# A change to a kernel

A Trainium2 kernel in raw Bass for eight cores. Each change is traced through the code before it is run; then its result is given, and at the end why.

## The inputs

From the reference program:

~~~python
D_MODEL = 1024
BATCH = 16
SEQ = 4096
DEPTH = 1
GRID_W = 64
CTX_LEN = 256
POOL_WIDTH = 512
POOL_WINDOWS = (2, 4, 8, 16)
POOL_GROUPS = len(POOL_WINDOWS)
POOL_GC = POOL_WIDTH // POOL_GROUPS
N_HEADS = 16
N_KV_HEADS = 4
GROUP = N_HEADS // N_KV_HEADS
HEAD_DIM = 64
ATTN_WIDTH = N_HEADS * HEAD_DIM
KV_WIDTH = N_KV_HEADS * HEAD_DIM
WINDOW = 128
Q_BLOCK = 128
ROPE_BASE = 10000.0
ROPE_AXIS_DIM = HEAD_DIM // 2
EPS = 1e-6
NEG_INF = -1e30
SPLITS = (POOL_WIDTH, POOL_WIDTH, ATTN_WIDTH, KV_WIDTH, KV_WIDTH, ATTN_WIDTH, 2 * D_MODEL)
IN_WIDTH = POOL_WIDTH * 2 + ATTN_WIDTH * 2 + KV_WIDTH * 2 + 2 * D_MODEL
K_OFF = 2 * POOL_WIDTH + ATTN_WIDTH
V_OFF = K_OFF + KV_WIDTH
kernel_name = "hybrid_pool_window_gqa_dit_block"
def setup_inputs(seed: int = 0) -> dict:
    key = jax.random.key(seed)
    ks = jax.random.split(key, 16)
    f32 = jnp.float32
    nrm = lambda k, shp, s: jax.random.normal(k, shp, f32) * s
    return {
        "x": nrm(ks[0], (BATCH, SEQ, D_MODEL), 1.0),
        "c": nrm(ks[1], (BATCH, D_MODEL), 1.0),
        "ctx": nrm(ks[2], (BATCH, CTX_LEN, D_MODEL), 1.0),
        "c_ctx": nrm(ks[3], (D_MODEL,), 1.0),
        "w_mod": nrm(ks[4], (DEPTH, D_MODEL, 3 * D_MODEL), 0.5 * D_MODEL ** -0.5),
        "b_mod": nrm(ks[5], (DEPTH, 3 * D_MODEL), 0.02),
        "norm_pre_g": 1.0 + nrm(ks[6], (DEPTH, D_MODEL), 0.05),
        "norm_post_g": 1.0 + nrm(ks[7], (DEPTH, D_MODEL), 0.05),
        "w_in": nrm(ks[8], (DEPTH, D_MODEL, IN_WIDTH), D_MODEL ** -0.5),
        "pool_w": nrm(ks[9], (DEPTH, POOL_GROUPS, POOL_GC, POOL_GC), POOL_GC ** -0.5),
        "pool_scale": 0.5 + nrm(ks[10], (DEPTH, POOL_WIDTH), 0.1),
        "sink": nrm(ks[11], (DEPTH, N_HEADS), 0.5),
        "w_branch_a": nrm(ks[12], (DEPTH, POOL_WIDTH, D_MODEL), POOL_WIDTH ** -0.5),
        "w_branch_b": nrm(ks[13], (DEPTH, ATTN_WIDTH, D_MODEL), ATTN_WIDTH ** -0.5),
        "w_out": nrm(ks[14], (DEPTH, D_MODEL, D_MODEL), D_MODEL ** -0.5),
    }
~~~

## The kernel

This version passes the check below. Parts that the changes do not touch are left out, as marked.

~~~python
import numpy as np
from contextlib import ExitStack
import concourse.bass as bass
import concourse.mybir as mybir
from concourse.ap import AP
from concourse.bass_utils import run_bass_kernel_spmd
F32 = mybir.dt.float32
BF16 = mybir.dt.bfloat16
AF = mybir.ActivationFunctionType
ALU = mybir.AluOpType
D = 1024
NCORES = 8
BPC = 2
CTX = 256
EPS = 1e-6
BIG = 3.0e38
NWB = 11
POOL_WINDOWS = (2, 4, 8, 16)
ENGINES = ("pe", "act", "dve", "pool", "sp")
class Buf:
    __slots__ = ("name", "last_w", "readers", "excl", "touch")
    def __init__(self, name, excl=False):
        self.name = name
        self.last_w = None
        self.readers = []
        self.touch = 0
        self.excl = excl
class Tracker:
    def __init__(self):
        self.ops = {e: [] for e in ENGINES}
        self.count = {}
        self.known = {e: {} for e in ENGINES}
        self.snap = {}
        self.opn = 0
    def _need(self, eng, ev, waits):
# ... lines 36 to 42 left out
        if val > self.count.get(key, 0):
            raise RuntimeError(f"pending event {ev} needed by {eng}")
        waits[key] = max(waits.get(key, 0), val)
    def _apply_waits(self, eng, waits):
        kn = self.known[eng]
        for key, val in waits.items():
# ... lines 49 to 51 left out
            if sn:
                for k2, v2 in sn.items():
                    if kn.get(k2, 0) < v2:
                        kn[k2] = v2
    def emit(self, eng, fn, reads=(), writes=(), inc=True, dma_sem=None):
        waits = {}
        self.opn += 1
# ... lines 59 to 87 left out
        for b in writes:
            b.last_w = ev
            b.readers = []
        self.ops[eng].append((sorted(waits.items()), fn, incspec))
        return ev
    def barrier(self):
        allv = dict(self.count)
        for eng in ENGINES:
# ... lines 96 to 102 left out
            if waits:
                self.ops[eng].append((sorted(waits.items()), None, None))
    def final_wait(self, eng, keys):
        waits = {k: self.count[k] for k in keys if self.count.get(k, 0) > 0}
        self._apply_waits(eng, waits)
        self.ops[eng].append((sorted(waits.items()), None, None))
    def replay_engine(self, eng, eobj, sems):
        for waits, fn, incspec in self.ops[eng]:
            for key, val in waits:
                eobj.wait_ge(sems[key], val)
            if fn is None:
                continue
            ins = fn(eobj)
            if incspec is not None:
                ins.then_inc(sems[incspec[0]], incspec[1])
def rope_tables(L):
    nt = L // 128
    t = np.arange(L)
    freqs = (10000.0 ** (-np.arange(16, dtype=np.float64) / 16.0)).astype(np.float32)
    out = np.zeros((128, 2, L), np.float64)
    for a, pos in enumerate((t // 64, t % 64)):
        ang = (freqs[:, None] * pos.astype(np.float32)[None, :]).astype(np.float32).astype(np.float64)
        for g in range(4):
            out[32 * g + 16 * a:32 * g + 16 * a + 16, 0] = np.cos(ang)
            out[32 * g + 16 * a:32 * g + 16 * a + 16, 1] = np.sin(ang)
    return np.ascontiguousarray(out.reshape(128, 2, nt, 128).transpose(2, 0, 1, 3).reshape(nt, 128, 256).astype(np.float32))
def edge_tables():
    out = np.ones((2, 4, 8), np.float64)
    for g, w in enumerate(POOL_WINDOWS):
        h = w // 2
        for c in range(8):
            if c < h:
                out[0, g, c] = w / (c + h)
            back = 8 - c
            if back < h:
                out[1, g, c] = w / (back + h)
    return np.ascontiguousarray(np.broadcast_to(out.reshape(1, 64), (128, 64)).astype(np.float32))
def mask_tables():
    kk = np.arange(128)[:, None]
    qq = np.arange(128)[None, :]
    m = np.zeros((128, 2, 128), np.float32)
    m[:, 0, :] = np.where(qq <= kk, BIG, 0.0)
    m[:, 1, :] = np.where(kk <= qq, BIG, 0.0)
    return m.reshape(128, 256)
def build_program(L, STOP=0):
    NT = L // 128
    nc = bass.Bass("TRN2", target_bir_lowering=False, dynamic_dma_scratch_size=2048)
    def din(name, shape):
        return nc.dram_tensor(name, list(shape), F32, kind="ExternalInput").ap()
    x_d = din("x", [BPC, L, D])
    ctx_d = din("ctx", [BPC, CTX, D])
    cT_d = din("cT", [128, 32])
    win_d = din("w_in", [NWB, 128, 4096])
    wa_d = din("w_a", [128, 4096])
    wb_d = din("w_b", [128, 8192])
    wout_d = din("w_o", [128, 8192])
    poolw_d = din("pool_w", [128, 512])
    wmod_d = din("w_mod", [6, 128, 4096])
    bmodT_d = din("b_modT", [128, 24])
# ... lines 162 to 165 left out
    sink_d = din("sink", [1, 16])
    rope_d = din("rope", [NT, 128, 256])
    wxa_d = din("w_xaT", [128, 4096])
    edge_d = din("edge", [128, 64])
    mask_d = din("mask", [128, 256])
    y_d = nc.dram_tensor("y", [BPC, L, D], F32, kind="ExternalOutput").ap()
    ggs_d = nc.dram_tensor("gg_scr", [BPC, D], F32, kind="ExternalOutput").ap()
    tr = Tracker()
    E = tr.emit
    es = ExitStack()
    semkeys = list(ENGINES)
    def pstep(t):
        return t[:].ap[0][0]
    def view(t, off, dims):
        a = t[:]
        return AP(a.tensor, a.offset + off, [[a.ap[0][0], 128]] + [list(d) for d in dims])
    def pview(t, p0, pn, off, dims):
        a = t[p0:p0 + pn]
        return AP(a.tensor, a.offset + off, [[a.ap[0][0], pn]] + [list(d) for d in dims])
    with es:
        def view2(t):
            a = t[:].bitcast(BF16)
            return AP(a.tensor, a.offset, [list(a.ap[0]), [1024, 8], [1, 1024]])
        def sb(name, shape, dt, stack=es):
            return stack.enter_context(nc.sbuf_tensor("s_" + name, list(shape), dt))
        W = sb("W", [128, NWB, 8, 512], BF16)
        Wa = sb("Wa", [128, 4, D], BF16)
        wmf = [sb(f"wmf{i}", [128, 8, 512], F32) for i in range(2)]
        Wb, Wo = [view2(t) for t in wmf]
        ident = sb("ident", [128, 128], BF16)
        ident4 = sb("ident4", [4, 4], F32)
        edge = sb("edge", [128, 2, 4, 8], F32)
        maskb = sb("maskb", [128, 2, 128], BF16)
        mh = sb("mh", [128, 1], F32)
        gs = sb("gs", [128, 32], F32)
        sh = sb("sh", [128, 32], F32)
        gg = sb("gg", [128, D], F32)
        esink = sb("esink", [128, 16], F32)
        NR = 4
        NH = 4
        NS = 4
        kTc = [sb(f"kTc{i}", [128, 2, CTX], BF16) for i in range(2)]
        vc = [sb(f"vc{i}", [128, 2, 4, 66], BF16) for i in range(2)]
        xs_ = [sb(f"xt{i}", [128, D], F32) for i in range(2)]
        xr = sb("xr", [128, D], F32)
        ropet = sb("ropet", [128, 2, 128], F32)
        xsb = sb("xsb", [128, D], BF16)
        hT = [sb(f"hT{i}", [128, 8, 128], BF16) for i in range(NH)]
        qT = [sb(f"qT{i}", [128, 2, 4, 128], BF16) for i in range(2)]
        scr = [sb(f"scr{i}", [128, 512], F32) for i in range(NS)]
        ub = sb("ub", [128, 512], F32)
        kT = [sb(f"kT{i}", [128, 2, 128], BF16) for i in range(NR)]
        Vr = [sb(f"Vr{i}", [128, 4, 66], BF16) for i in range(NR)]
        XW = NR * 128 + 16
        xp = sb("xp", [128, 4, XW], BF16)
        sA = sb("sA", [128, 4, 142], F32)
        sB = sb("sB", [128, 3, 140], F32)
        ttmp = sb("ttmp", [128, 512], BF16)
        Gb = sb("Gb", [128, D], BF16)
        Ga = sb("Ga", [128, 512], BF16)
        Tm = [sb(f"Tm{i}", [128, 512], BF16) for i in range(2)]
        PT = sb("PT", [128, 5, 4, 512], BF16)
        ya = sb("ya", [128, 512], BF16)
        yb = sb("yb", [128, D], BF16)
        hTc = AP(yb[:].tensor, yb[:].offset, [list(yb[:].ap[0]), [128, 8], [1, 128]])
        ybT = sb("ybT", [128, 8, 128], BF16)
        mg = sb("mg", [128, D], BF16)
        mgT = sb("mgT", [128, 8, 128], BF16)
        small = sb("small", [128, 48], F32)
        NPB = 8
        pbank = [es.enter_context(nc.psum_tensor(f"pb{i}", [128, 512], F32)) for i in range(NPB)]
        pbuf = [Buf(f"pb{i}", excl=True) for i in range(NPB)]
        def _lru(bufs):
            i = min(range(len(bufs)), key=lambda j: bufs[j].touch)
            tr.opn += 1
            bufs[i].touch = tr.opn
            return i
        def next_bank():
            i = _lru(pbuf)
            return pbank[i], pbuf[i]
        B = {}
        def bf(name):
            if name not in B:
                B[name] = Buf(name)
            return B[name]
        dma_sems = []
        def dsem(name):
            if name not in dma_sems:
                dma_sems.append(name)
            return name
        E("pool", lambda e: e.memset(mh[:], -0.5), writes=[bf("mh")])
        def ld(dst_ap, src_ap, bname):
            s_ = dsem("d_" + bname)
            E("sp", lambda e: e.dma_start(out=dst_ap, in_=src_ap), writes=[bf(bname)], dma_sem=s_)
        tmp_off = [0]
        def early(n):
            a = tmp_off[0]
            tmp_off[0] += n
            return xr[:, a:a + n]
# ... lines 265 to 270 left out
        EARLY = [bf(n) for n in ("sinkb", "cT", "sc", "mT", "bmodT", "gpreT", "grow0")]
        def make_ident(t, n, nm):
            E("pool", lambda e: e.memset(t[:], 0.0), writes=[bf(nm)])
            E("pool", lambda e: e.affine_select(out=t[:], in_=t[:], pattern=[[-1, n]], compare_op=ALU.not_equal,
                                                fill=1.0, base=0, channel_multiplier=1),
              reads=[bf(nm)], writes=[bf(nm)])
        make_ident(ident4, 4, "ident4")
        make_ident(ident, 128, "ident")
        def f32_blocks(t, off):
            a = t[:].bitcast(F32)
            return AP(a.tensor, a.offset + off, [list(a.ap[0]), [1, 4096]])
        def f32_at(t, off, k, n):
            a = t[:].bitcast(F32)
            return AP(a.tensor, a.offset + off + k * 512, [list(a.ap[0]), [1, n]])
        wm_home = {0: (wmf[0], None), 1: (wmf[1], None), 2: (W, 7), 3: (W, 9), 4: (wmf[0], None), 5: (wmf[1], None)}
        def wm_bufs(blk):
            return [bf(f"wmf{blk % 2}")] if wm_home[blk][1] is None else [bf(f"W{wm_home[blk][1] + i}") for i in range(2)]
        def wm_rhs(blk, k):
            t, b0 = wm_home[blk]
            return t[:, k, :] if b0 is None else f32_at(t, b0 * 2048, k, 512)
        def load_wmod(blk, q):
            t, b0 = wm_home[blk]
            dst = view(t, 0, [[1, 4096]]) if b0 is None else f32_blocks(t, b0 * 2048)
            E(q, lambda e: e.dma_start(out=dst, in_=wmod_d[blk]), writes=wm_bufs(blk), dma_sem=dsem(f"d_wm{blk}"))
        def load_cast(dst, src, bname, reads=(), also=()):
            E("pool", lambda e: e.dma_start(out=dst, in_=src), reads=reads, writes=[bf(bname)] + list(also), dma_sem=dsem("d_c" + bname))
        def load_w(blk, reads=()):
            load_cast(view(W, blk * 4096, [[1, 4096]]), win_d[blk], f"W{blk}", reads=reads)
        def flat2(t):
            a = t[:].bitcast(BF16)
            return AP(a.tensor, a.offset, [list(a.ap[0]), [1, 8192]])
        def mod_mm(blk):
            pg, pgb = next_bank()
            for k in range(8):
                E("pe", lambda e, k=k: e.matmul(out=pg[0:4, :], lhsT=sc[:, k * 4:(k + 1) * 4], rhs=wm_rhs(blk, k),
                                                start=(k == 0), stop=(k == 7)),
                  reads=wm_bufs(blk) + [bf("sc")], writes=[pgb], inc=(k == 7))
            return pg, pgb
        def mod_row(blk, pg, pgb):
            mr, mrb = scr[blk % 2][0:4, :], bf(f"scr{blk % 2}")
            E("dve", lambda e: e.tensor_copy(out=mr, in_=pg[0:4, :]), reads=[pgb], writes=[mrb])
# ... lines 312 to 339 left out
        def mod_end():
            E("dve", lambda e: e.tensor_copy(out=sh[:], in_=mT[:, 0:32]), reads=[bf("mT")], writes=[bf("sh")])
            E("dve", lambda e: e.scalar_tensor_tensor(out=view(gs, 0, [[4, 8], [1, 4]]), in0=view(mT, 32, [[4, 8], [1, 4]]), scalar=1.0,
                                                      in1=view(gpreT, 0, [[1, 8], [0, 4]]), op0=ALU.add, op1=ALU.mult),
              reads=[bf("mT"), bf("gpreT")], writes=[bf("gs")])
            E("dve", lambda e: e.tensor_scalar_mul(out=gs[:], in0=gs[:], scalar1=32.0), reads=[bf("gs")], writes=[bf("gs")])
        def weights_a():
            load_w(0, reads=[bf("W7")])
            load_cast(view(PT, 0, [[1, 4096]]), wxa_d, "wxaT")
            load_w(2)
            load_w(3)
        def weights_b():
            load_wmod(4, "pool")
            load_wmod(5, "pool")
            load_w(4)
            load_w(5)
            load_w(6)
            load_cast(view(maskb, 0, [[1, 256]]), mask_d, "maskb")
        def weights_c():
            load_w(7)
            load_cast(view(Wa, 0, [[1, 4096]]), wa_d, "Wa", also=[bf("st2"), bf("st3")])
            load_w(8)
        def weights_d():
            load_cast(flat2(wmf[0]), wb_d, "wmf0")
            load_w(9)
            load_w(10)
            load_cast(flat2(wmf[1]), wout_d, "wmf1")
        def load_gg(b):
            E("sp", lambda e: e.dma_start(out=gg[:], in_=ggs_d[b:b + 1, :].partition_broadcast(128)),
              reads=[bf("ggs0"), bf("ggs1")], writes=[bf("gg")], dma_sem=dsem("d_gg"))
        TT = BPC * NT
# ... lines 371 to 373 left out
        def next_scr():
            j = scr_n[0] % NS
            scr_n[0] += 1
            return scr[j], bf(f"scr{j}")
        def make_wp():
            for g in range(4):
                E("dve", lambda e, g=g: e.scalar_tensor_tensor(out=mg[:, g * 128:(g + 1) * 128], in0=scr[3][:, g * 128:(g + 1) * 128],
                                                               scalar=-1.0 / POOL_WINDOWS[g], in1=scr[2][:, g * 128:(g + 1) * 128],
                                                               op0=ALU.mult, op1=ALU.mult),
                  reads=[bf("scr2"), bf("scr3")], writes=[bf("Wp")])
        def fold_pool():
            for k in range(8):
                pb, pbb = next_bank()
                for g in range(4):
                    E("pe", lambda e, k=k, g=g, pb=pb: e.matmul(out=pb[:, g * 128:(g + 1) * 128], lhsT=view(PT, g * 1024 + k * 128, [[1, 128]]),
                                                                rhs=mg[:, g * 128:(g + 1) * 128], start=True, stop=True),
                      reads=[bf("wxaT"), bf("Wp")], writes=[pbb], inc=(g == 3))
                if k % 2 == 0:
                    E("act", lambda e, k=k, pb=pb: e.activation(out=W[:, 1, k, :], in_=pb[:, :], func=AF.Copy), reads=[pbb], writes=[bf("W1")])
                else:
                    E("dve", lambda e, k=k, pb=pb: e.tensor_copy(out=W[:, 1, k, :], in_=pb[:, :]), reads=[pbb], writes=[bf("W1b")])
        for j in range(NR):
            E("pool", lambda e, j=j: e.memset(Vr[j][:, :, 64:66], 1.0), writes=[bf(f"Vr{j}")])
        for j in range(BPC):
            E("pool", lambda e, j=j: e.memset(vc[j % 2][:, :, :, 64:66], 1.0), writes=[bf(f"vc{j % 2}_0"), bf(f"vc{j % 2}_1")])
        loads_n = [0]
        norms_n = [0]
        def load_item(kind, j):
            slot = loads_n[0] % 2
            loads_n[0] += 1
            src = ctx_d[j // 2, (j % 2) * 128:(j % 2 + 1) * 128, :] if kind == "ctx" else x_d[j // NT, (j % NT) * 128:(j % NT + 1) * 128, :]
            E("sp", lambda e: e.dma_start(out=xs_[slot][:], in_=src), writes=[bf(f"xt{slot}")], dma_sem=dsem(f"d_x{slot}"))
        def load_rope(t):
            E("sp", lambda e: e.dma_start(out=view(ropet, 0, [[1, 256]]), in_=rope_d[t % NT]), writes=[bf("ropet")], dma_sem=dsem("d_rope"))
        def norm_src():
            slot = norms_n[0] % 2
            return xs_[slot][:], bf(f"xt{slot}")
        def norm_sq(src=None):
            xt, xb = src or norm_src()
            E("act", lambda e: e.activation(out=xsb[:], in_=xt, func=AF.Square, accum_out=small[:, 0:1]),
              reads=[xb], writes=[bf("xsb"), bf("ss")])
        def norm_rs():
            E("dve", lambda e: e.tensor_scalar_add(out=small[:, 1:2], in0=small[:, 0:1], scalar1=c_eps1), reads=[bf("ss")], writes=[bf("ssb")])
            E("pool", lambda e: e.tensor_tensor(out=small[:, 2:3], in0=small[:, 1:2], in1=mh[:], op=ALU.pow),
              reads=[bf("ssb"), bf("mh")], writes=[bf("rstd")])
        def norm_sc(src=None):
            xt, xb = src or norm_src()
            if src is None:
                norms_n[0] += 1
            E("act", lambda e: e.activation(out=xsb[:], in_=xt, func=AF.Copy, scale=small[:, 2:3]),
              reads=[xb, bf("rstd")], writes=[bf("xsb")])
        def norm_front(src=None):
            norm_sq(src)
            norm_rs()
            norm_sc(src)
        STAGE = [(PT, 2048, "st0"), (PT, 3072, "st1"), (Wa, 0, "st2"), (Wa, 1024, "st3")]
        def staged(i):
            t, off, nm = STAGE[i]
            a = t[:].bitcast(F32)
            return AP(a.tensor, a.offset + off, [list(a.ap[0]), [1, D]]), bf(nm)
        def load_staged(i, src, reads=()):
            dst, b_ = staged(i)
            E("sp", lambda e: e.dma_start(out=dst, in_=src), reads=reads, writes=[b_], dma_sem=dsem(f"d_st{i}"))
        def yb_bufs(k):
            return [bf(f"yb{k // 2}_{2 * (k % 2) + r}") for r in range(2)]
        FRONT = 3
        ALL_YB = [b for k in range(8) for b in yb_bufs(k)]
        def turn(dst, src, rd, wr, sem):
            E("sp", lambda e: e.dma_start(out=dst, in_=src, transpose=True), reads=rd, writes=wr, dma_sem=dsem(sem))
        def turn_pe(src, rds, ks=range(8)):
            pb, pbb = next_bank()
            tp = pb[:].bitcast(BF16)
            for k in ks:
                E("pe", lambda e, k=k: e.transpose(out=tp[:, k * 128:(k + 1) * 128], in_=src[:, k * 128:(k + 1) * 128], identity=ident[:]),
                  reads=rds[k] + [bf("ident")], writes=[pbb], inc=(k == ks[-1]))
            return tp, pbb
        def norm_mod(dst, nm, j, src=None, srcb=None, also=False, ks=range(8)):
            for k in ks:
                E("dve", lambda e, k=k: e.tensor_scalar(out=dst[:, k, :], in0=(dst[:, k, :] if src is None else src[:, k * 128:(k + 1) * 128]),
                                                        scalar1=gs[:, k * 4 + j:k * 4 + j + 1], scalar2=sh[:, k * 4 + j:k * 4 + j + 1],
                                                        op0=ALU.mult, op1=ALU.add),
                  reads=[bf(f"{nm}_{k}") if src is None else srcb, bf("gs"), bf("sh")], writes=[bf(f"{nm}_{k}")] + (also(k) if also else []))
        def turn_lat(t):
            if t > FRONT:
                turn(hT[t % NH][:], xsb[:], [bf("xsb")], [bf(f"hT{t % NH}_{k}") for k in range(8)], f"d_thT{t % NH}")
# ... lines 459 to 466 left out
        CT = [(hTc, "hTc"), (ybT[:], "ybTc")]
        def ct_also(j, k=None):
            if j:
                return [bf("ybT")]
            return ALL_YB if k is None else yb_bufs(k)
        def turn_front(dst, names, also=()):
            tp, tpb = turn_pe(xsb, [[bf("xsb")]] * 8)
            flat = AP(dst.tensor, dst.offset, [list(dst.ap[0]), [1, D]])
            E("act", lambda e: e.activation(out=flat, in_=tp, func=AF.Copy), reads=[tpb], writes=[bf(n) for n in names] + list(also))
        def turn_ctx(j):
            h, hn = CT[j]
            turn_front(h, [f"{hn}_{k}" for k in range(8)], ct_also(j))
        def mod_ctx(j):
            h, hn = CT[j]
            norm_mod(h, hn, 2, also=lambda k: ct_also(j, k))
        def tok_cols(pb, pbb, h, hn, wblk, c0, n, last=True, also=()):
            for k in range(8):
                E("pe", lambda e, k=k: e.matmul(out=pb[:, c0:c0 + n], lhsT=h[:, k, :], rhs=W[:, wblk, k, c0:c0 + n],
                                                start=(k == 0), stop=(k == 7)),
                  reads=[bf(f"{hn}_{k}"), bf(f"W{wblk}")] + list(also), writes=[pbb], inc=(k == 7 and last))
        def feat_cols(pb, pbb, h, hn, wblk, nch=4, last=True, also=()):
            for c in range(nch):
                for k in range(8):
                    E("pe", lambda e, c=c, k=k: e.matmul(out=pb[:, c * 128:(c + 1) * 128], lhsT=W[:, wblk, k, c * 128:(c + 1) * 128], rhs=h[:, k, :],
                                                         start=(k == 0), stop=(k == 7)),
                      reads=[bf(f"{hn}_{k}"), bf(f"W{wblk}")] + list(also), writes=[pbb], inc=(k == 7 and c == nch - 1 and last))
        def tok_block(t, wblk):
            pb, pbb = next_bank()
            tok_cols(pb, pbb, hT[t % NH], f"hT{t % NH}", wblk, 0, 512)
            return pb, pbb
        def feat_block(t, wblk, also=()):
            pb, pbb = next_bank()
            feat_cols(pb, pbb, hT[t % NH], f"hT{t % NH}", wblk, also=also)
            return pb, pbb
        def kv_mm(h, hn, also=()):
            pb, pbb = next_bank()
            feat_cols(pb, pbb, h, hn, 0, nch=2, last=False)
            tok_cols(pb, pbb, h, hn, 0, 256, 256, also=also)
            return pb, pbb
        def P_kv(t):
            pb, pbb = kv_mm(hT[t % NH], f"hT{t % NH}")
            r = t % NR
            rp, rpb = ropet, bf("ropet")
            E("act", lambda e: e.activation(out=Vr[r][:, :, 0:64], in_=view(pb, 256, [[64, 4], [1, 64]]), func=AF.Copy),
              reads=[pbb], writes=[bf(f"Vr{r}")])
            s, sb_ = next_scr()
            E("dve", lambda e: e.tensor_tensor(out=view(s, 0, [[128, 2], [1, 128]]), in0=view(pb, 0, [[128, 2], [1, 128]]),
                                               in1=view(rp, 0, [[0, 2], [1, 128]]), op=ALU.mult), reads=[pbb, rpb], writes=[sb_])
            E("dve", lambda e: e.tensor_tensor(out=view(s, 256, [[128, 2], [1, 128]]), in0=view(pb, 128, [[-128, 2], [1, 128]]),
                                               in1=view(rp, 128, [[0, 2], [1, 128]]), op=ALU.mult), reads=[pbb, rpb], writes=[sb_])
            for x in range(2):
                E("pool", lambda e, x=x: e.tensor_tensor(out=kT[r][:, x, :], in0=s[:, x * 128:(x + 1) * 128], in1=s[:, 256 + x * 128:384 + x * 128],
                                                         op=(ALU.subtract if x == 0 else ALU.add)), reads=[sb_], writes=[bf(f"kT{r}")])
        def ctx_kv(b, j):
            h, hn = CT[j]
            pb, pbb = kv_mm(h, hn, also=ct_also(j))
            E("act", lambda e: e.activation(out=vc[b % 2][:, j, :, 0:64], in_=view(pb, 256, [[64, 4], [1, 64]]), func=AF.Copy),
              reads=[pbb], writes=[bf(f"vc{b % 2}_{j}")])
            E("act", lambda e: e.activation(out=kTc[b % 2][:, :, j * 128:(j + 1) * 128], in_=view(pb, 0, [[128, 2], [1, 128]]), func=AF.Copy),
              reads=[pbb], writes=[bf(f"kTc{b % 2}_{j}")])
        def xpv(off, g0, ng, n):
            return view(xp, g0 * XW + off, [[XW, ng], [1, n]])
        def P_xa(t):
            pb, pbb = feat_block(t, 1, also=[bf("W1b")])
            r = t % NR
            E("act", lambda e: e.activation(out=xpv(8 + r * 128, 0, 4, 128), in_=view(pb, 0, [[128, 4], [1, 128]]), func=AF.Copy),
              reads=[pbb], writes=[bf(f"xp{r}")])
            if r == NR - 1 and (t + 1) % NT:
                E("pool", lambda e: e.tensor_copy(out=xpv(0, 0, 4, 8), in_=xpv(NR * 128, 0, 4, 8)), reads=[bf(f"xp{r}")], writes=[bf("xpl")])
            if r == 0:
                if t % NT:
                    E("pool", lambda e: e.tensor_copy(out=xpv(8 + NR * 128, 0, 4, 8), in_=xpv(8, 0, 4, 8)), reads=[bf("xp0")], writes=[bf("xpr")])
                else:
                    E("pool", lambda e: e.memset(xpv(0, 0, 4, 8), 0.0), writes=[bf("xpl")])
        def P_q(t):
            q = qT[t % 2]
            rp, rpb = ropet, bf("ropet")
            def mul(pbx, pbxb, cs):
                s, sb_ = next_scr()
                E("dve", lambda e: e.tensor_tensor(out=view(s, 0, [[128, 4], [1, 128]]), in0=view(pbx, 0, [[128, 4], [1, 128]]),
                                                   in1=view(rp, cs * 128, [[0, 4], [1, 128]]), op=ALU.mult), reads=[pbxb, rpb], writes=[sb_])
                return s, sb_
            def comb(x, a, b_, op):
                E("pool", lambda e: e.tensor_tensor(out=view(q, x * 512, [[1, 512]]), in0=a[0][:], in1=b_[0][:], op=op),
                  reads=[a[1], b_[1]], writes=[bf(f"qT{t % 2}_{x}")])
# ... lines 552 to 560 left out
            yield
        def gb(t, nb):
            pb, pbb = tok_block(t, 4 + nb)
            E("act", lambda e: e.activation(out=ttmp[:], in_=pb[:, :], func=AF.Tanh, scale=0.5), reads=[pbb], writes=[bf("ttmp")])
            E("dve", lambda e: e.scalar_tensor_tensor(out=Gb[:, nb * 512:(nb + 1) * 512], in0=ttmp[:], scalar=1.0, in1=pb[:, :],
                                                      op0=ALU.add, op1=ALU.mult),
              reads=[bf("ttmp"), pbb], writes=[bf(f"Gb{nb}")])
        def ga(t):
            pb, pbb = feat_block(t, 6)
            E("act", lambda e: e.activation(out=ttmp[:], in_=pb[:, :], func=AF.Tanh, scale=0.5), reads=[pbb], writes=[bf("ttmp")])
            E("dve", lambda e: e.scalar_tensor_tensor(out=Ga[:], in0=ttmp[:], scalar=1.0, in1=pb[:, :], op0=ALU.add, op1=ALU.mult),
              reads=[bf("ttmp"), pbb], writes=[bf("Ga")])
        def pool1(t):
# ... lines 574 to 579 left out
            def av(g0, ng, off, n):
                return view(sA, g0 * 142 + off, [[142, ng], [1, n]])
            def bv(g0, ng, off, n):
                return view(sB, (g0 - 1) * 140 + off, [[140, ng], [1, n]])
            def add(out, x, y, reads, writes):
                E("pool", lambda e: e.tensor_tensor(out=out, in0=x, in1=y, op=ALU.add), reads=reads, writes=writes)
            add(av(0, 4, 0, 142), xpv(o - 8, 0, 4, 142), xpv(o - 7, 0, 4, 142), rd, [a])
            add(bv(1, 3, 0, 140), av(1, 3, 0, 140), av(1, 3, 2, 140), [a], [b_])
            add(av(2, 2, 0, 136), bv(2, 2, 0, 136), bv(2, 2, 4, 136), [b_], [a])
            add(bv(3, 1, 0, 128), av(3, 1, 0, 128), av(3, 1, 8, 128), [a], [b_])
            res = [(av(0, 1, 7, 128), a), (bv(1, 1, 6, 128), b_), (av(2, 1, 4, 128), a), (bv(3, 1, 0, 128), b_)]
            if i == 0 or i == NT - 1:
                sd = 0 if i == 0 else 1
                c0 = 0 if i == 0 else 120
                offs = [av(0, 1, 7 + c0, 8), bv(1, 1, 6 + c0, 8), av(2, 1, 4 + c0, 8), bv(3, 1, c0, 8)]
                for g in range(4):
                    E("pool", lambda e, g=g, v=offs[g]: e.tensor_tensor(out=v, in0=v, in1=view(edge, (sd * 4 + g) * 8, [[8, 1], [1, 8]]), op=ALU.mult),
                      reads=[res[g][1], bf("edge")], writes=[res[g][1]])
            return res
        def pool2(t, res):
            r = t % NR
            for g in range(4):
                E("dve", lambda e, g=g: e.scalar_tensor_tensor(out=view(ya, g * 128, [[128, 1], [1, 128]]), in0=xpv(8 + r * 128, g, 1, 128),
                                                               scalar=float(POOL_WINDOWS[g]), in1=res[g][0], op0=ALU.mult, op1=ALU.subtract),
                  reads=[bf(f"xp{r}"), res[g][1]], writes=[bf(f"ya{g}")] + ([bf("ya")] if g == 0 else []))
            E("dve", lambda e: e.tensor_tensor(out=ya[:], in0=ya[:], in1=Ga[:], op=ALU.mult),
              reads=[bf(f"ya{g}") for g in range(4)] + [bf("Ga")], writes=[bf("ya")] + [bf(f"ya{g}") for g in range(4)])
        def blocks_of(t):
            i = t % NT
            out = []
            if i > 0:
                out.append(("lat", (t - 1) % NR, 0))
            out.append(("lat", t % NR, None))
            if i < NT - 1:
                out.append(("lat", (t + 1) % NR, 1))
            out += [("ctx", 0, None), ("ctx", 1, None)]
            return out
        def visit(t, jb):
            kind, idx, mk = blocks_of(t)[jb]
            b = (t // NT) % 2
            q = qT[t % 2]
            banks = [next_bank() for g in range(4)]
            for x in range(2):
                for g in range(4):
                    if kind == "lat":
                        lk, kb = pview(kT[idx], 32 * g, 32, x * 128, [[1, 128]]), bf(f"kT{idx}")
                    else:
                        lk, kb = pview(kTc[b], 32 * g, 32, x * CTX + idx * 128, [[1, 128]]), bf(f"kTc{b}_{idx}")
                    rq = pview(q, 32 * g, 32, x * 512, [[1, 512]])
                    E("pe", lambda e, lk=lk, rq=rq, g=g, x=x: e.matmul(out=banks[g][0][:, :], lhsT=lk, rhs=rq, start=(x == 0), stop=(x == 1)),
                      reads=[kb, bf(f"qT{t % 2}_{x}")], writes=[banks[g][1]], inc=(x == 1))
            for g in range(4):
                E("act", lambda e, g=g: e.activation(out=PT[:, jb, g, :], in_=banks[g][0][:, :], func=AF.Exp, scale=0.125),
                  reads=[banks[g][1]], writes=[bf(f"PT{jb}_{g}")] + ([bf(f"st{jb - 2}")] if t == 0 and jb in (2, 3) else []))
        def mask(t, jb):
            mk = blocks_of(t)[jb][2]
            if mk is None:
                return
            for hh in range(2):
                v = view(PT, (jb * 4 + 2 * hh) * 512, [[128, 8], [1, 128]])
                bs = [bf(f"PT{jb}_{2 * hh}"), bf(f"PT{jb}_{2 * hh + 1}")]
                E("dve", lambda e, v=v: e.tensor_tensor(out=v, in0=v, in1=view(maskb, mk * 128, [[0, 8], [1, 128]]), op=ALU.min),
                  reads=bs + [bf("maskb")], writes=bs)
        def pv(t, g):
            bl = blocks_of(t)
            b = (t // NT) % 2
            ob, obb = next_bank()
            for r in range(4):
                for jb, (kind, idx, mk) in enumerate(bl):
                    if kind == "lat":
                        rv, vb_ = pview(Vr[idx], 0, 128, g * 66, [[1, 65]]), bf(f"Vr{idx}")
                    else:
                        rv, vb_ = pview(vc[b], 0, 128, (idx * 4 + g) * 66, [[1, 65]]), bf(f"vc{b}_{idx}")
                    E("pe", lambda e, r=r, jb=jb, rv=rv: e.matmul(out=ob[:, r * 128:r * 128 + 65], lhsT=PT[:, jb, g, r * 128:(r + 1) * 128], rhs=rv,
                                                                 start=(jb == 0), stop=(jb == len(bl) - 1)),
                      reads=[bf(f"PT{jb}_{g}"), vb_], writes=[obb], inc=(r == 3 and jb == len(bl) - 1))
            dn, rc = 8 + 4 * g, 24 + 4 * g
            E("dve", lambda e: e.tensor_tensor(out=small[:, dn:dn + 4], in0=view(ob, 64, [[128, 4]]), in1=esink[:, 4 * g:4 * g + 4], op=ALU.add),
              reads=[obb, bf("esink")], writes=[bf(f"den{g}")])
            E("dve", lambda e: e.reciprocal(out=small[:, rc:rc + 4], in_=small[:, dn:dn + 4]), reads=[bf(f"den{g}")], writes=[bf(f"rec{g}")])
            for r in range(4):
                co = (4 * g + r) * 64
                E("dve", lambda e, r=r, co=co: e.scalar_tensor_tensor(out=yb[:, co:co + 64], in0=ob[:, r * 128:r * 128 + 64],
                                                                     scalar=small[:, rc + r:rc + r + 1], in1=Gb[:, co:co + 64],
                                                                     op0=ALU.mult, op1=ALU.mult),
                  reads=[obb, bf(f"rec{g}"), bf(f"Gb{g // 2}")], writes=[bf(f"yb{g}_{r}")])
        def do_ybT(t):
            if t >= FRONT:
                turn(ybT[:], yb[:], ALL_YB, [bf("ybT")], "d_tyb")
            else:
                tp, tpb = turn_pe(yb, [yb_bufs(c) for c in range(8)])
                E("dve", lambda e: e.tensor_copy(out=view(ybT, 0, [[1, 1024]]), in_=tp), reads=[tpb], writes=[bf("ybT")])
        tm_n = [0]
        def gm(t, wblk):
            j = tm_n[0] % 2
            tm_n[0] += 1
            pb, pbb = tok_block(t, wblk)
            E("act", lambda e: e.activation(out=Tm[j][:], in_=pb[:, :], func=AF.Tanh, scale=0.5), reads=[pbb], writes=[bf(f"Tm{j}")])
            return Tm[j], bf(f"Tm{j}")
        def gate_mul(tm, pb, pbb, s, sb_):
            E("dve", lambda e: e.scalar_tensor_tensor(out=s[:], in0=tm[0][:], scalar=1.0, in1=pb[:, :], op0=ALU.add, op1=ALU.mult),
              reads=[tm[1], pbb], writes=[sb_])
            return s, sb_
        def A_mm(tm, rd):
            pa, pab = next_bank()
            for k in range(4):
# ... lines 686 to 688 left out
            return gate_mul(tm, pa, pab, ub, bf("ub"))
        def B_mm(tm, rd, u):
            pbk, pbkb = next_bank()
            for k in range(8):
# ... lines 693 to 698 left out
        def do_mgT(t):
            if t >= FRONT - 1:
                turn(mgT[:], mg[:], [bf("mg0"), bf("mg1")], [bf("mgT")], "d_tmg")
            else:
                tp, tpb = turn_pe(mg, [[bf(f"mg{c // 4}")] for c in range(8)])
                E("act", lambda e: e.activation(out=view(mgT, 0, [[1, 1024]]), in_=tp, func=AF.Copy), reads=[tpb], writes=[bf("mgT")])
        def turn_mg_half(h):
            tp, tpb = turn_pe(mg, [[bf(f"mg{c // 4}")] for c in range(8)], ks=range(4 * h, 4 * h + 4))
            E("act", lambda e: e.activation(out=view(hT[TT % NH], h * 512, [[1, 512]]), in_=tp[:, h * 512:(h + 1) * 512], func=AF.Copy),
              reads=[tpb], writes=[bf(f"hT{TT % NH}_{k}") for k in range(4 * h, 4 * h + 4)])
# ... lines 709 to 738 left out
        def load_res(t):
            E("sp", lambda e: e.dma_start(out=xr[:], in_=x_d[t // NT, (t % NT) * 128:(t % NT + 1) * 128, :]), writes=[bf("xr0"), bf("xr1")] + (EARLY if t == 0 else []),
              dma_sem=dsem("d_xr"))
        def out_mm(t, nb, src=mgT, nm=None):
            pb, pbb = next_bank()
            for k in range(8):
# ... lines 745 to 753 left out
        def out_stat(t):
            E("dve", lambda e: e.scalar_tensor_tensor(out=small[:, 5:6], in0=small[:, 3:4], scalar=c_eps2, in1=small[:, 4:5], op0=ALU.add, op1=ALU.add),
              reads=[bf("ss2_0"), bf("ss2_1")], writes=[bf("ss2s")])
            E("pool", lambda e: e.tensor_tensor(out=small[:, 6:7], in0=small[:, 5:6], in1=mh[:], op=ALU.pow),
              reads=[bf("ss2s"), bf("mh")], writes=[bf("r2")])
        def out_evac(t, so):
            for nb in range(2):
                s, sb_ = so[nb]
                E("dve", lambda e, nb=nb, s=s: e.scalar_tensor_tensor(out=xr[:, nb * 512:(nb + 1) * 512], in0=s[:], scalar=small[:, 6:7],
                                                                    in1=xr[:, nb * 512:(nb + 1) * 512], op0=ALU.mult, op1=ALU.add),
                  reads=[sb_, bf("r2"), bf(f"xr{nb}")], writes=[bf(f"xr{nb}")])
            E("sp", lambda e: e.dma_start(out=y_d[t // NT, (t % NT) * 128:(t % NT + 1) * 128, :], in_=xr[:]), reads=[bf("xr0"), bf("xr1")], writes=[bf("xr0"), bf("xr1")],
              dma_sem=dsem("d_y"))
        seq = [("ctx", 0), ("ctx", 1)] + [("lat", t) for t in range(2, TT)]
        seq_n = [0]
        def next_load():
            if seq_n[0] < len(seq):
                load_item(*seq[seq_n[0]])
                seq_n[0] += 1
        def start_loads():
            next_load()
            next_load()
        def period(p):
            hasA, hasG, hasP, hasO = 0 <= p < TT, 0 <= p - 1 < TT, 0 <= p + 1 < TT, 0 <= p - 2 < TT
            nxt = p >= 0 and p + 2 < TT
            nb = len(blocks_of(p)) if hasA else 0
            visits = iter(range(nb))
            pend = []
            def vis():
                for m in pend:
                    mask(p, m)
                pend.clear()
                jb = next(visits, None)
                if jb is not None:
                    visit(p, jb)
                    pend.append(jb)
            if p == 1:
                load_gg(0)
            if hasO:
                load_res(p - 2)
            vis()
            if hasP:
                P_kv(p + 1)
            if hasG:
                tm = gm(p - 1, 7)
            vis()
            if hasG:
                u = A_mm(tm, 0)
            if hasO:
                so = [out_mm(p - 2, nb_) for nb_ in range(2)]
                out_stat(p - 2)
                if (p - 1) % NT == 0 and p - 1 < TT:
                    load_gg((p - 1) // NT)
            vis()
            if hasP:
                P_xa(p + 1)
            if hasG:
                tm = gm(p - 1, 8)
            vis()
            if hasO:
                out_evac(p - 2, so)
            if nxt:
                norm_sq()
            q = P_q(p + 1) if hasP else iter(())
            next(q, None)
            if nxt:
                norm_rs()
            next(q, None)
# ... lines 822 to 937 left out
        for k in list(ENGINES) + dma_sems:
            sems[k] = es.enter_context(nc.semaphore(k))
        with nc.Block() as block:
            @block.sync
            def _(e):
                tr.replay_engine("sp", e, sems)
            @block.scalar
            def _(e):
                tr.replay_engine("act", e, sems)
            @block.vector
            def _(e):
                tr.replay_engine("dve", e, sems)
            @block.gpsimd
            def _(e):
                tr.replay_engine("pool", e, sems)
            @block.tensor
            def _(e):
                tr.replay_engine("pe", e, sems)
# ... lines 956 to 959 left out
    def split_halves(a, nr):
        a = a.reshape(D, 4, nr, 2, 2, 16)
        return a.transpose(0, 4, 2, 1, 3, 5).reshape(D, -1)
# ... lines 963 to 972 left out
    def blocks(a):
        n = a.shape[1] // 512
        return f(a.reshape(8, 128, n, 512).transpose(2, 1, 0, 3).reshape(n, 128, 4096))
    def rows(a):
        return f(a.reshape(-1, 128, a.shape[1]).transpose(1, 0, 2).reshape(128, -1))
# ... lines 978 to 997 left out
_PROGRAMS = {}
def kernel_impl(x, c, ctx, c_ctx, w_mod, b_mod, norm_pre_g, norm_post_g, w_in, pool_w, pool_scale,
                sink, w_branch_a, w_branch_b, w_out):
    x = np.asarray(x, dtype=np.float32)
    c = np.asarray(c, dtype=np.float32)
    ctx = np.asarray(ctx, dtype=np.float32)
    c_ctx = np.asarray(c_ctx, dtype=np.float32)
    Bn, L, _ = x.shape
# ... lines 1006 to 1009 left out
    for core in range(NCORES):
        bs = slice(core * BPC, (core + 1) * BPC)
# ... lines 1012 to 1026 left out
def kernel(**inputs):
    return kernel_impl(**inputs)
~~~

## The check

Each version is built for the chip and then run in the instruction-level simulator with its race detector on. The run must end, and the outputs must be finite and agree with the reference within bounds. A version can fail by a data race, a semaphore race, a deadlock, NaN or inf, wrong values, a read of memory that it has not written, or a refusal by the build. The simulator fills memory that was never written with NaN and refuses most reads of bytes that still belong to an earlier tile.

## Change 1, to the kernel above

~~~diff
--- before.py
+++ after.py
@@ -138,12 +138,14 @@
                 out[1, g, c] = w / (back + h)
     return np.ascontiguousarray(np.broadcast_to(out.reshape(1, 64), (128, 64)).astype(np.float32))
 def mask_tables():
-    kk = np.arange(128)[:, None]
-    qq = np.arange(128)[None, :]
-    m = np.zeros((128, 2, 128), np.float32)
-    m[:, 0, :] = np.where(qq <= kk, BIG, 0.0)
-    m[:, 1, :] = np.where(kk <= qq, BIG, 0.0)
-    return m.reshape(128, 256)
+    p = np.arange(128)[:, None]
+    q = np.arange(128)[None, :]
+    lo = p < 64
+    m = np.zeros((128, 256), np.float32)
+    m[:, 0:128] = np.where(np.where(lo, p <= q, q <= p), BIG, 0.0)
+    m[:, 128:192] = np.where(lo & (q[:, 0:64] <= p), BIG, 0.0)
+    m[:, 192:256] = np.where(~lo & (p <= q[:, 64:128]), BIG, 0.0)
+    return m
 def build_program(L, STOP=0):
     NT = L // 128
     nc = bass.Bass("TRN2", target_bir_lowering=False, dynamic_dma_scratch_size=2048)
@@ -202,6 +204,7 @@
         gg = sb("gg", [128, D], F32)
         esink = sb("esink", [128, 16], F32)
         NR = 4
+        NV = 3
         NH = 4
         NS = 4
         kTc = [sb(f"kTc{i}", [128, 2, CTX], BF16) for i in range(2)]
@@ -214,8 +217,10 @@
         qT = [sb(f"qT{i}", [128, 2, 4, 128], BF16) for i in range(2)]
         scr = [sb(f"scr{i}", [128, 512], F32) for i in range(NS)]
         ub = sb("ub", [128, 512], F32)
-        kT = [sb(f"kT{i}", [128, 2, 128], BF16) for i in range(NR)]
-        Vr = [sb(f"Vr{i}", [128, 4, 66], BF16) for i in range(NR)]
+        kTo = sb("kTo", [128, 2, 128], BF16)
+        kTp = sb("kTp", [128, NV, 2, 128], BF16)
+        Vr = [sb(f"Vr{i}", [128, 4, 66], BF16) for i in range(NV)]
+        VA = sb("VA", [128, 4, 66], BF16)
         XW = NR * 128 + 16
         xp = sb("xp", [128, 4, XW], BF16)
         sA = sb("sA", [128, 4, 142], F32)
@@ -392,8 +397,10 @@
                     E("act", lambda e, k=k, pb=pb: e.activation(out=W[:, 1, k, :], in_=pb[:, :], func=AF.Copy), reads=[pbb], writes=[bf("W1")])
                 else:
                     E("dve", lambda e, k=k, pb=pb: e.tensor_copy(out=W[:, 1, k, :], in_=pb[:, :]), reads=[pbb], writes=[bf("W1b")])
-        for j in range(NR):
-            E("pool", lambda e, j=j: e.memset(Vr[j][:, :, 64:66], 1.0), writes=[bf(f"Vr{j}")])
+        def v_ones(j):
+            E("pool", lambda e: e.memset(Vr[j][:, :, 64:66], 1.0), writes=[bf(f"Vr{j}")])
+        for j in range(NV):
+            v_ones(j)
         for j in range(BPC):
             E("pool", lambda e, j=j: e.memset(vc[j % 2][:, :, :, 64:66], 1.0), writes=[bf(f"vc{j % 2}_0"), bf(f"vc{j % 2}_1")])
         loads_n = [0]
@@ -503,20 +510,50 @@
             feat_cols(pb, pbb, h, hn, 0, nch=2, last=False)
             tok_cols(pb, pbb, h, hn, 0, 256, 256, also=also)
             return pb, pbb
+        zeroed = set()
+        def khalf(t, h):
+            sl = (t + 1 - h) % NV
+            return sl * 256 + 64 * h, bf(f"kh{h}_{sl}")
+        def V_edges(t):
+            i, o = t % NT, (t - 1) % NV
+            prev, nxt = Vr[o], Vr[(t + 1) % NV]
+            pb_, nb_ = bf(f"Vr{o}"), bf(f"Vr{(t + 1) % NV}")
+            def half(dst, h, src, rd, wr):
+                d = pview(dst, 64 * h, 64, 0, [[1, 264]])
+                if src is None:
+                    E("pool", lambda e: e.memset(d, 0.0), writes=[wr])
+                else:
+                    sp_ = pview(src, 64 * h, 64, 0, [[1, 264]])
+                    E("pool", lambda e: e.tensor_copy(out=d, in_=sp_), reads=[rd], writes=[wr])
+            half(VA, 1, prev if i > 0 else None, pb_, bf("VA"))
+            half(VA, 0, nxt if i < NT - 1 else None, nb_, bf("VA"))
+            half(prev, 1, nxt if i < NT - 1 else None, nb_, pb_)
+            if i == 0:
+                half(prev, 0, None, None, pb_)
+            if i in (0, NT - 1):
+                zeroed.add(o)
         def P_kv(t):
             pb, pbb = kv_mm(hT[t % NH], f"hT{t % NH}")
             r = t % NR
             rp, rpb = ropet, bf("ropet")
-            E("act", lambda e: e.activation(out=Vr[r][:, :, 0:64], in_=view(pb, 256, [[64, 4], [1, 64]]), func=AF.Copy),
-              reads=[pbb], writes=[bf(f"Vr{r}")])
+            if t % NV in zeroed:
+                zeroed.discard(t % NV)
+                v_ones(t % NV)
+            E("act", lambda e: e.activation(out=Vr[t % NV][:, :, 0:64], in_=view(pb, 256, [[64, 4], [1, 64]]), func=AF.Copy),
+              reads=[pbb], writes=[bf(f"Vr{t % NV}")])
             s, sb_ = next_scr()
             E("dve", lambda e: e.tensor_tensor(out=view(s, 0, [[128, 2], [1, 128]]), in0=view(pb, 0, [[128, 2], [1, 128]]),
                                                in1=view(rp, 0, [[0, 2], [1, 128]]), op=ALU.mult), reads=[pbb, rpb], writes=[sb_])
             E("dve", lambda e: e.tensor_tensor(out=view(s, 256, [[128, 2], [1, 128]]), in0=view(pb, 128, [[-128, 2], [1, 128]]),
                                                in1=view(rp, 128, [[0, 2], [1, 128]]), op=ALU.mult), reads=[pbb, rpb], writes=[sb_])
+            (o0, b0), (o1, b1) = khalf(t, 0), khalf(t, 1)
+            def comb(out, x, dims, wr):
+                E("pool", lambda e: e.tensor_tensor(out=out, in0=view(s, x * 128, dims), in1=view(s, 256 + x * 128, dims),
+                                                    op=(ALU.subtract if x == 0 else ALU.add)), reads=[sb_], writes=wr)
             for x in range(2):
-                E("pool", lambda e, x=x: e.tensor_tensor(out=kT[r][:, x, :], in0=s[:, x * 128:(x + 1) * 128], in1=s[:, 256 + x * 128:384 + x * 128],
-                                                         op=(ALU.subtract if x == 0 else ALU.add)), reads=[sb_], writes=[bf(f"kT{r}")])
+                comb(view(kTp, o0 + x * 128, [[o1 - o0, 2], [1, 64]]), x, [[64, 2], [1, 64]], [b0, b1])
+            for x in range(2):
+                comb(kTo[:, x, :], x, [[1, 128]], [bf("kTo")])
         def ctx_kv(b, j):
             h, hn = CT[j]
             pb, pbb = kv_mm(h, hn, also=ct_also(j))
@@ -604,50 +641,67 @@
                   reads=[bf(f"xp{r}"), res[g][1]], writes=[bf(f"ya{g}")] + ([bf("ya")] if g == 0 else []))
             E("dve", lambda e: e.tensor_tensor(out=ya[:], in0=ya[:], in1=Ga[:], op=ALU.mult),
               reads=[bf(f"ya{g}") for g in range(4)] + [bf("Ga")], writes=[bf("ya")] + [bf(f"ya{g}") for g in range(4)])
-        def blocks_of(t):
-            i = t % NT
-            out = []
-            if i > 0:
-                out.append(("lat", (t - 1) % NR, 0))
-            out.append(("lat", t % NR, None))
-            if i < NT - 1:
-                out.append(("lat", (t + 1) % NR, 1))
-            out += [("ctx", 0, None), ("ctx", 1, None)]
-            return out
+        BLOCKS = (("own", 0), ("ctx", 0), ("near", 0), ("far", 0), ("ctx", 1))
         def visit(t, jb):
-            kind, idx, mk = blocks_of(t)[jb]
-            b = (t // NT) % 2
+            kind, idx = BLOCKS[jb]
+            i, b = t % NT, (t // NT) % 2
+            prev = t - 1 if i > 0 else t
+            nxt = t + 1 if i < NT - 1 else t
             q = qT[t % 2]
             banks = [next_bank() for g in range(4)]
+            def score(g, x, out, lk, rq, kb):
+                E("pe", lambda e: e.matmul(out=out, lhsT=lk, rhs=rq, start=(x == 0), stop=(x == 1)),
+                  reads=kb + [bf(f"qT{t % 2}_{x}")], writes=[banks[g][1]], inc=(x == 1))
             for x in range(2):
                 for g in range(4):
-                    if kind == "lat":
-                        lk, kb = pview(kT[idx], 32 * g, 32, x * 128, [[1, 128]]), bf(f"kT{idx}")
+                    pbk = banks[g][0]
+                    edge_tile = kind == "near" and prev + 2 != nxt
+                    if kind == "far" or edge_tile:
+                        n = 512 if edge_tile else 256
+                        for h in range(2):
+                            o, kb = khalf((nxt, prev)[h] if edge_tile else (prev, nxt)[h], h)
+                            rq = [[1, 512]] if edge_tile else [[128, 4], [1, 64]]
+                            score(g, x, pbk[64 * h:64 * h + 64, 0:n], pview(kTp, 32 * g, 32, o + x * 128, [[1, 64]]),
+                                  pview(q, 32 * g, 32, x * 512 + (0 if edge_tile else 64 * h), rq), [kb])
+                        continue
+                    if kind == "own":
+                        lk, kb = pview(kTo, 32 * g, 32, x * 128, [[1, 128]]), [bf("kTo")]
+                    elif kind == "near":
+                        lk, kb = pview(kTp, 32 * g, 32, khalf(nxt, 0)[0] + x * 128, [[1, 128]]), [khalf(nxt, 0)[1], khalf(prev, 1)[1]]
                     else:
-                        lk, kb = pview(kTc[b], 32 * g, 32, x * CTX + idx * 128, [[1, 128]]), bf(f"kTc{b}_{idx}")
-                    rq = pview(q, 32 * g, 32, x * 512, [[1, 512]])
-                    E("pe", lambda e, lk=lk, rq=rq, g=g, x=x: e.matmul(out=banks[g][0][:, :], lhsT=lk, rhs=rq, start=(x == 0), stop=(x == 1)),
-                      reads=[kb, bf(f"qT{t % 2}_{x}")], writes=[banks[g][1]], inc=(x == 1))
+                        lk, kb = pview(kTc[b], 32 * g, 32, x * CTX + idx * 128, [[1, 128]]), [bf(f"kTc{b}_{idx}")]
+                    score(g, x, pbk[:, :], lk, pview(q, 32 * g, 32, x * 512, [[1, 512]]), kb)
+            if kind == "far":
+                for g in range(4):
+                    E("act", lambda e, g=g: e.activation(out=view(PT, (jb * 4 + g) * 512, [[128, 4], [1, 64]]), in_=view(banks[g][0], 0, [[64, 4], [1, 64]]),
+                                                         func=AF.Exp, scale=0.125),
+                      reads=[banks[g][1]], writes=[bf(f"PT{jb}_{g}")] + ([bf(f"st{jb - 2}")] if t == 0 else []))
+                return
             for g in range(4):
                 E("act", lambda e, g=g: e.activation(out=PT[:, jb, g, :], in_=banks[g][0][:, :], func=AF.Exp, scale=0.125),
                   reads=[banks[g][1]], writes=[bf(f"PT{jb}_{g}")] + ([bf(f"st{jb - 2}")] if t == 0 and jb in (2, 3) else []))
         def mask(t, jb):
-            mk = blocks_of(t)[jb][2]
-            if mk is None:
-                return
+            kind = BLOCKS[jb][0]
+            parts = {"near": [(0, 0, 0, 128)], "far": [(64, 0, 192, 64), (0, 0, 128, 64)]}.get(kind, [])
             for hh in range(2):
-                v = view(PT, (jb * 4 + 2 * hh) * 512, [[128, 8], [1, 128]])
+                o = (jb * 4 + 2 * hh) * 512
                 bs = [bf(f"PT{jb}_{2 * hh}"), bf(f"PT{jb}_{2 * hh + 1}")]
-                E("dve", lambda e, v=v: e.tensor_tensor(out=v, in0=v, in1=view(maskb, mk * 128, [[0, 8], [1, 128]]), op=ALU.min),
-                  reads=bs + [bf("maskb")], writes=bs)
+                for co, ci, cm, n in parts:
+                    E("dve", lambda e, co=co, ci=ci, cm=cm, n=n, o=o: e.tensor_tensor(
+                        out=view(PT, o + co, [[128, 8], [1, n]]), in0=view(PT, o + ci, [[128, 8], [1, n]]),
+                        in1=view(maskb, cm, [[0, 8], [1, n]]), op=ALU.min),
+                      reads=bs + [bf("maskb")], writes=bs)
         def pv(t, g):
-            bl = blocks_of(t)
+            bl = BLOCKS
             b = (t // NT) % 2
             ob, obb = next_bank()
             for r in range(4):
-                for jb, (kind, idx, mk) in enumerate(bl):
-                    if kind == "lat":
-                        rv, vb_ = pview(Vr[idx], 0, 128, g * 66, [[1, 65]]), bf(f"Vr{idx}")
+                for jb, (kind, idx) in enumerate(bl):
+                    if kind == "near":
+                        rv, vb_ = pview(VA, 0, 128, g * 66, [[1, 65]]), bf("VA")
+                    elif kind != "ctx":
+                        sl = (t if kind == "own" else t - 1) % NV
+                        rv, vb_ = pview(Vr[sl], 0, 128, g * 66, [[1, 65]]), bf(f"Vr{sl}")
                     else:
                         rv, vb_ = pview(vc[b], 0, 128, (idx * 4 + g) * 66, [[1, 65]]), bf(f"vc{b}_{idx}")
                     E("pe", lambda e, r=r, jb=jb, rv=rv: e.matmul(out=ob[:, r * 128:r * 128 + 65], lhsT=PT[:, jb, g, r * 128:(r + 1) * 128], rhs=rv,
@@ -776,7 +830,7 @@
         def period(p):
             hasA, hasG, hasP, hasO = 0 <= p < TT, 0 <= p - 1 < TT, 0 <= p + 1 < TT, 0 <= p - 2 < TT
             nxt = p >= 0 and p + 2 < TT
-            nb = len(blocks_of(p)) if hasA else 0
+            nb = len(BLOCKS) if hasA else 0
             visits = iter(range(nb))
             pend = []
             def vis():
@@ -794,6 +848,8 @@
             vis()
             if hasP:
                 P_kv(p + 1)
+            if hasA:
+                V_edges(p)
             if hasG:
                 tm = gm(p - 1, 7)
             vis()
~~~

### Trace

1. Hunks in order.
- `mask_tables`: same shape [128, 256], new contents in columns 0:128, 128:192, 192:256.
- `NV = 3`; `kT` ring replaced by `kTo` and `kTp` [128, 3, 2, 128]; `Vr` has 3 slots; new `VA`.
- `v_ones` over 3 slots.
- `khalf`, `V_edges`, `zeroed`: Pool copies and memsets on 64-partition halves of `VA` and `Vr[(t-1)%3]`.
- `P_kv`: V into `Vr[t % NV]`; K into two halves of `kTp` and into `kTo`.
- `BLOCKS`: always five blocks; `visit` gains half-partition matmuls; a narrower Exp for "far".
- `mask`, `pv`: new parts and new V sources.
- `period`: `nb` is 5; `V_edges(p)` follows `P_kv(p + 1)`.

2. Space. Before: `kT` 4×512 = 2048 B, `Vr` 4×528 = 2112 B, 4160 B. After: 512 + 1536 + 3×528 + 528 = 4160 B. Unchanged.

3. `khalf` offsets: h=0 gives ((t+1)%3)·256, h=1 gives (t%3)·256+64.
- t=0: o0=256, o1=64, step −192.
- t=1: o0=512, o1=320, step −192.
- t=2: o0=0, o1=576, step +576.
The largest element is 576+128+63 = 767 of 768. The step is in a later dim and stays inside the row. Slot s holds the low keys of tile s−1 and the high keys of tile s. For "near", `khalf(nxt, 0)` is slot (t+2)%3 and `khalf(prev, 1)` is (t−1)%3, the same slot, so the 128-wide `lhsT` is low keys of t+1 and high keys of t−1.

4. Who writes `kTp` before the first reads? `P_kv(0)` writes `kh0_1`, `kh1_0`; `P_kv(1)` writes `kh0_2`, `kh1_1`. Tile 0 has prev=0, nxt=1, so `edge_tile` holds. Near reads `khalf(1,0)` = `kh0_2` and `khalf(0,1)` = `kh1_0`; far reads `kh0_1` and `kh1_1`. All four are written. Tile 31 near reads `khalf(31,0)` = `kh0_2` and `khalf(30,1)` = `kh1_0`. `P_kv(32)` writes `kh0_0` and `kh1_2`, so neither is lost. In general `P_kv(p+1)` overwrites low of p−2 and high of p−2, both dead.

5. `kTo` has one slot. Period p issues `vis()` for jb=0 ("own") before `P_kv(p + 1)`. The reads carry `bf("kTo")` on both x, the last with `inc=(x == 1)`, and the Pool write lists the same name. The non-incrementing reads resolve at the group's next increment, which is emitted before the write. `emit` is partly left out.

6. Half-partition matmuls and the written-bits. Per bank g the order is (x0,h0,start), (x0,h1,start), (x1,h0), (x1,h1). Do two open groups clash in one bank? The Trainium skill, "PSUM — Partial Sum Buffer", states that the start flag clears bits only on the 32-partition quadrants written, and that groups in different quadrants are independent. h0 writes partitions 0:64, h1 writes 64:128, so the sums are sound. Its warning concerns different row tiles writing one bank: bank g is written only from rows 32g, both operands start at 32g, and outputs start at 0 or 64. Both x=1 matmuls increment; the Exp waits on the last writer, h1, and matmuls complete in program order. The moving pattern `[[128, 4], [1, 64]]` has 256 elements, matching `0:n`.

7. Far Exp and masks. Exp reads columns 0:256 of all 128 partitions, all written, and writes PT columns r·128+0:64. The first mask part reads 0:64 and writes 64:128 with mask columns 192:256; the second rewrites 0:64 in place. Both list `bs` as read and write, so the tracker orders the same-engine pair. Every PT column is written before `pv`. Window |Δ| ≤ 128: previous-tile key k is valid when q ≤ k, next-tile key when k ≤ q.
- Near: p<64 next keys, `p <= q`; p≥64 previous keys, `q <= p`. Right.
- Far low: previous keys k<64 need q ≤ k, so q<64; columns 128:192 give it and zero p≥64.
- Far high: next keys k≥64 against `q` offset 64, mask `p <= q[:, 64:128]`, zero for p<64. Right.

8. `V_edges`, middle tile t=5: o=1, nxt slot 0. `VA` high takes V4 high, `VA` low V6 low, then `Vr[1]` high takes V6 high. The `VA` read of `Vr[1]` precedes the overwrite under one name, on the same partitions. `Vr[1]` was already patched? It was `nxt` at t=3 and own at t=4, never modified until now. `P_kv(7)` then overwrites columns 0:64 in period 6, after `pv(5)` if `pv(p)` lies in period p (lines left out); the ones columns are copied ones. Starts at partitions 0 and 64 match for source and destination.

9. First tile. `Vr[2]` has only columns 64:66 written. `V_edges(0)`: `VA` high zero, `VA` low from `Vr[1]`, `Vr[2]` high from V1, low zero. All bytes `pv(0)` reads are written. Zero V with zero ones-column cancels the dummy half scores in numerator and denominator; those scores are finite exps of real keys. `zeroed` = {2}, and `P_kv(2)` restores the ones before writing V.

10. Batch boundary, NT=32. t=31: o=0, `Vr[0]` high zeroed, `zeroed` = {0}. `P_kv(32)` wrote slot 2, untouched. Period 32: `P_kv(33)` hits slot 0, calls `v_ones(0)`, writes V33. `V_edges(32)`: o=1 (V31, dead): high from slot 0, low zero, `zeroed` = {1}; `P_kv(34)` restores it. t=63: nothing read from nxt. Consistent.

11. PT as staging. `st0` is f32 offset 2048, bf16 4096, jb=2; `st1` is jb=3. Tile 0 keeps those names on near (common path) and far (`st{jb - 2}`). `wxaT` covers jb 0 and 1, consumed by earlier PE matmuls as visit 0 and 1 timing is unchanged in `period`. jb=4 now occurs on edge tiles too; region 8192:10240 lies inside PT.

12. Timing of ctx reads. ctx0 is visit 1 in both old tile 0? Old tile 0 was own, next, ctx0, ctx1, so ctx0 moves from third to second `vis()`; ctx1 moves to the fifth. The calls to `ctx_kv` are in lines left out. If batch 1's context were produced inside period 32 the read would precede it; the two-slot `kTc` fits earlier production, but the printed lines do not decide it. The fifth visit and final mask flush exist for middle tiles, which had `nb` = 5 already.

13. Banks and neighbours. `visit` still takes four banks through `next_bank`, tracked by name. The extra Pool `comb` ops read `s` under `sb_`, with no new `next_scr` call between. The waits of `kT{r}` are replaced by those of the `kh` names and of `kTo`.

14. Weighing. No printed line yields a certain fault. The riskiest new access is the pair of open groups in one bank, closed by `pbk[64 * h:64 * h + 64, 0:n]` putting them in disjoint quadrants; next is the earlier ctx0 read, which depends on unseen lines. The version is expected to pass.

Verdict before the run: it passes the check (chance of passing: 70 in 100).

### Result

The version failed with a data race.

~~~text
RaceCondition: Serialization hazard (Pool instruction with Q7 core 4 writing SBUF partitions 64-79 then Pool instruction with Q7 core 0 writing SBUF partitions 64-79): the earlier instruction is Pool instruction #48 and engine Pool is only synchronized with Pool instructions through #47 when the current instruction issues; two Q7 cores both reading, or both writing, the same 16 SBUF partitions at the same time can corrupt data and hang the Pool engine (seen on trn2 hardware). Make the Pool engine wait for the earlier instruction's completion before it issues the current one.
Earlier instruction:
I-13271 :  PL TensorTensor out=[dt.bfloat16@s_kTo_set+128:[[256, 128], [1, 128]]] in=[dt.float32@s_scr3_set+128:[[512, 128], [1, 128]], dt.float32@s_scr3_set+384:[[512, 128], [1, 128]]] op=AluOpType.add  update:S[pool]++1
Current instruction:
I-13272 :  PL Memset out=[dt.bfloat16@s_VA_set+16896:[[264, 64], [1, 264]]] mode=Const constant=0  update:S[pool]++1
~~~

## Trying a fix

The message pairs Pool instruction #48, the `op=add` write of `kTo[:, 1, :]` that ends `P_kv(1)`, with the first Pool op of `V_edges(0)`, the memset of `VA` at element 16896 = 64·264. Pool counts its Q7 cores from the operand's start partition. Core 4 writes partitions 64-79 in the add and core 0 writes them in the memset. The buffers share no name, so `emit` adds no wait, and Pool is synchronized only through #47. The line that set it off is `d = pview(dst, 64 * h, 64, 0, [[1, 264]])` with h=1 on Pool. Later calls of `half(VA, 1, ...)` repeat it, memset or copy, and after `half(prev, 1, ...)` the next full-width Pool op can meet it in reverse. A repair can keep both sides ordered or take these ops off Pool. Moving `half` to the Vector engine covers both sides with one helper; a single wait would not.

~~~diff
--- before.py
+++ after.py
@@ -522,8 +522,8 @@
                 d = pview(dst, 64 * h, 64, 0, [[1, 264]])
                 if src is None:
-                    E("pool", lambda e: e.memset(d, 0.0), writes=[wr])
+                    E("dve", lambda e: e.memset(d, 0.0), writes=[wr])
                 else:
                     sp_ = pview(src, 64 * h, 64, 0, [[1, 264]])
-                    E("pool", lambda e: e.tensor_copy(out=d, in_=sp_), reads=[rd], writes=[wr])
+                    E("dve", lambda e: e.tensor_copy(out=d, in_=sp_), reads=[rd], writes=[wr])
             half(VA, 1, prev if i > 0 else None, pb_, bf("VA"))
             half(VA, 0, nxt if i < NT - 1 else None, nb_, bf("VA"))
~~~

No printed Pool operand then starts above partition 0, so each Q7 core keeps its own partitions. The names `VA` and `Vr` still order the halves against the Pool `v_ones`, the ScalarE V writes and the matmuls, now across engines. Each half op has at most one input, and space is unchanged. The remaining risks were hidden by this early stop: the place of `pv` in the left-out lines, the earlier ctx0 visit, and the half-bank matmul groups. Chance of passing: 82 in 100.

The patched version passed the check.

The run confirms that with both branches of `half` on the Vector engine the reported hazard is gone, and that none of the risks named in the forecast fails this check. It does not test the two edited lines apart, and the patched version was not run on a chip. The patch cures the fault and keeps every part of the change. It gives up Pool's share of this work, which now queues among the Vector engine's instructions. Completion waits on Pool before and after the halves at 64 would be another place to mend.

## Why change 1 failed

The rule comes from the message: two Pool instructions in which different Q7 cores both write, or both read, the same 16 partitions need a completion wait between them, here even on different tensors. Before the change the printed Pool operands all started at partition 0, so each core kept its own partitions. On trn2 such a meeting has been seen to corrupt data and hang the engine, as the message says; whether it happens depends on timing.

The trace in hindsight. Step 13, "Banks and neighbours", looked among the Pool instructions only at "The extra Pool `comb` ops" and their reads of `s`, and never set the last `comb` beside the first `half` of `V_edges`, although `period` prints `P_kv(p + 1)` directly before `V_edges(p)`. Step 8's "Starts at partitions 0 and 64 match for source and destination" is true, but it compares the operands of one instruction. The trace orders Pool instructions only where they share a name, and never sets one that starts at partition 64 beside one that starts at 0.

The placements in steps 3, 4, 8 and 9 hold. Step 14's "No printed line yields a certain fault" is false. Its other risks, the half-bank groups and the earlier ctx0 read, stand unchanged in the patched version, which passed.

To carry over. When a change adds a Pool instruction whose operand starts at a partition other than 0, such as a 64-partition half at 64, check the Pool instructions before and after it that cover the same partitions from another start. Look for a completion wait between them even where they share no tensor or buffer name.
